# A change to a kernel

A Trainium2 kernel in raw Bass. Each change is traced through the code before it is run; then its result is given, and at the end why.

## The inputs

From the reference program:

~~~python
D_MODEL = 2048
BATCH = 1
SEQ = 256
DEPTH = 1
CHUNK = 64
LN_EPS = 1e-5
D_LRU = 1024
N_LRU_BLOCKS = 8
LRU_BLOCK = D_LRU // N_LRU_BLOCKS
CONV_W = 4
LRU_C = 8.0
N_HEADS = 8
HEAD_DIM = 128
D_ATT = N_HEADS * HEAD_DIM
N_IDX_HEADS = 16
IDX_DIM = 64
TOPK_MAX = 256
Q_BLOCK = 128
ROPE_THETA = 500000.0
ROT_ATT = HEAD_DIM // 4
ROT_IDX = IDX_DIM // 4
D_MIX = D_LRU + D_ATT
IN_SPLITS = (D_LRU, D_LRU, D_ATT, D_ATT, D_ATT, N_IDX_HEADS * IDX_DIM, IDX_DIM, N_IDX_HEADS)
D_IN = sum(IN_SPLITS)
PEER_HEADS = 8
N_KEYS = 128
N_EXPERTS = N_KEYS * N_KEYS
PEER_KEY_DIM = 256
PEER_TOPK = 16
TOK_BLOCK = 128
DEEPNORM_ALPHA = (2.0 * DEPTH) ** 0.25
DEEPNORM_BETA = (8.0 * DEPTH) ** -0.25
kernel_name = "hybrid_rglru_dsa_peer_deepnorm_adaln"
~~~

The reference program's inputs, by name, type and shape:

~~~text
x: float32 [1, 256, 2048]
c: float32 [1, 2048]
positions: int32 [1, 256]
w_ada: float32 [1, 2048, 12288]
b_ada: float32 [1, 12288]
w_in: float32 [1, 2048, 6224]
conv_w: float32 [1, 4, 1024]
conv_b: float32 [1, 1024]
w_rg_a: float32 [1, 8, 128, 128]
b_rg_a: float32 [1, 1024]
w_rg_x: float32 [1, 8, 128, 128]
b_rg_x: float32 [1, 1024]
lru_lambda: float32 [1, 1024]
k_idx_g: float32 [1, 64]
w_out: float32 [1, 2048, 2048]
ln1_g: float32 [1, 2048]
ln1_b: float32 [1, 2048]
w_pq: float32 [1, 2048, 2048]
peer_sub_keys: float32 [1, 8, 2, 128, 128]
peer_u: float32 [1, 16384, 2048]
peer_v: float32 [1, 16384, 2048]
ln2_g: float32 [1, 2048]
ln2_b: float32 [1, 2048]
~~~

## The kernel

This version passes the check below. Parts that the changes do not touch are left out, as marked.

~~~python
from contextlib import ExitStack
import numpy as np
import concourse.bass as bass
from concourse import mybir
ALU = mybir.AluOpType
ACT = mybir.ActivationFunctionType
AX = mybir.AxisListType
F32 = mybir.dt.float32
I32 = mybir.dt.int32
U32 = mybir.dt.uint32
P = 128
SEQ = 256
TB = SEQ // P
D = 2048
KT = D // P
D_LRU = 1024
NLT = D_LRU // P
CONV_W = 4
NH, HD = 8, 128
NI, ID = 16, 64
CHUNK = 64
TOPK = 64
D_IN = 2 * D_LRU + 3 * NH * HD + NI * ID + ID + NI
COL_Q, COL_QI, COL_KI = 2 * D_LRU, 2 * D_LRU + 3 * NH * HD, 2 * D_LRU + 3 * NH * HD + NI * ID
NT = D_IN - COL_Q
T_Q, T_K, T_V, T_QI, T_KI, T_WI = 0, 1024, 2048, 3072, 4096, 4160
PH, NK, PK = 8, 128, 16
EPS = 1e-5
ALPHA = 2.0 ** 0.25
ROPE_THETA = 500000.0
RA, RI = 16, 8
NF = RA + RI
NEG = -1.0e30
TAKEN = -3.0e38
PIECE_K = 4
NPIECE = KT // PIECE_K
CW = 512
RING = 3
ARING = 4
NGR = 8
FIRST_SLOT = RING
NPAIR = 4
DVE_ROWS = (2, 5, 8, 11)
PE_ROWS = tuple(k for k in range(PK) if k not in DVE_ROWS)
NPE = len(PE_ROWS)
NDIAG = 8
LO, HI = 0, 1
SH1, SC1, GT1, SH2, SC2, GT2 = range(6)
CHUNKS = [(w, c) for w, n in (("qi", 2), ("xl", 2), ("gl", 2), ("q", 2), ("k", 2), ("v", 2), ("wo", 4), ("pq", 4))
          for c in range(n)]
ADA = [(g, half) for g in (SH1, SC1, GT1, SC2, SH2, GT2) for half in range(2)]
ADA_PE = 1
PAIR_PIECES = 2 * NPIECE
_dve = [(i, n) for i in range(len(ADA)) if i != ADA_PE for n in range(PAIR_PIECES)]
ADA_PIECES = []
for _n in range(PAIR_PIECES):
    ADA_PIECES += _dve[3 * _n:3 * _n + 3] + [(ADA_PE, _n)]
ADA_PIECES += _dve[3 * PAIR_PIECES:]
ADA_POS = {piece: n for n, piece in enumerate(ADA_PIECES)}
_pairs = [i for i in range(len(ADA)) if i != ADA_PE]
ADA_SLOT = {i: n % 2 for n, i in enumerate(_pairs)}
ADA_BEFORE = {i: _pairs[n - 2] for n, i in enumerate(_pairs) if n >= 2}
JOBS = [("par", 0, "dve"), ("row", 0, "act")] + [("zt", i, "act") for i in range(4)]
JOBS += [("ada", 0, "dve"), ("row", 1, "act"), ("par", 1, "dve")] + [("ada", i, "dve") for i in range(1, 4)]
JOBS += [("kiwi", 0, "act"), ("qi", 0, "act"), ("qi", 1, "act"), ("ada", 4, "dve"), ("xl", 0, "act")]
JOBS += [("kit", 0, "act"), ("qit", 0, "act"), ("qit", 1, "act"), ("ada", 5, "dve"), ("xl", 1, "act"), ("ada", 6, "dve")]
JOBS += [("lg", i, "act") for i in range(6)]
JOBS += [("gl", 0, "act"), ("gl", 1, "act")] + [("gate", i, "act") for i in range(4)]
JOBS += [("ada", 7, "dve"), ("q", 0, "act"), ("ada", 8, "dve"), ("q", 1, "act"), ("ada", 9, "dve"), ("k", 0, "act"), ("ada", 10, "dve")]
JOBS += [("k", 1, "act"), ("v", 0, "act"), ("ada", 11, "dve")]
JOBS += [("qt", 0, "act"), ("qt", 1, "act"), ("kt", 0, "act"), ("kt", 1, "act")]
JOBS += [("at", 0, "dve"), ("at", 1, "dve"), ("at", 2, "dve"), ("v", 1, "act")]
JOBS += [("pt", 0, "act"), ("pt", 1, "act"), ("pv", 0, "act"), ("pt", 2, "act"), ("pv", 1, "act"), ("pv", 2, "act")]
JOBS += [("bc", (GT1, 0), "act"), ("bc", (GT1, 1), "act"), ("wo", 0, "dve")]
JOBS += [("bc", (SC2, 0), "act"), ("bc", (SC2, 1), "act"), ("wo", 1, "dve")]
JOBS += [("bc", (SH2, 0), "act"), ("bc", (SH2, 1), "act"), ("wo", 2, "dve"), ("wo", 3, "dve")]
JOBS += [("ut", 0, "act"), ("ut", 1, "act"), ("skt", 0, "act"), ("skt", 1, "act")]
JOBS += [("bc", (GT2, 0), "act"), ("bc", (GT2, 1), "act"), ("ut", 2, "act"), ("ut", 3, "act")]
JOBS += [("pq", "first", "act"), ("sc", "first", "act"), ("pq", 0, "act"), ("sc", 0, "act")]
for _c in range(1, 4):
    JOBS += [("pq", _c, "act"), ("sc", _c, "act")]
JOB_AT = {(kind, i): n for n, (kind, i, _) in enumerate(JOBS)}
JOB_ENG = [e for _, _, e in JOBS]
BC_SEEN = [i for k, i, _ in JOBS if k == "bc"]
PAR_C, PAR_BADA = 0, KT
PAR_CW, PAR_CB, PAR_BA, PAR_BX, PAR_LAM = 112, 144, 152, 160, 168
NPAR = 176
UNITS = [(0, 0, 8, P), (1, 0, 4, SEQ), (1, 4, 4, SEQ)]
LG_UNITS = [(0, 0, 8, P), (0, 8, 8, P)] + [(1, 4 * i, 4, SEQ) for i in range(4)]
class Steps:
    def __init__(self, eng, sem):
        self.eng, self.sem, self.n = eng, sem, 0
    def mark(self, ins):
        ins.then_inc(self.sem, 1)
        self.n += 1
    def settle(self):
        self.eng.wait_ge(self.sem, self.n)
    def restart(self):
        self.settle()
        self.eng.sem_clear(self.sem)
        self.n = 0
    def seq(self, ins):
        self.mark(ins)
        self.settle()
def lg_col(j, n, keys):
    return ((j % 2) * (n // 2) + j // 2) * keys
def take(eng, sem):
    eng.wait_ge(sem, 1)
    eng.sem_clear(sem)
def build_layer(nc, x, c, positions, w_ada, b_ada, w_in, conv_w, conv_b, w_rg_a, b_rg_a, w_rg_x, b_rg_x,
                lru_lambda, k_idx_g, w_out, ln1_g, ln1_b, w_pq, peer_sub_keys, peer_u, peer_v, ln2_g, ln2_b, out):
    ctx = ExitStack()
    with ctx:
        def sb(name, shape, dt=F32):
            return ctx.enter_context(nc.sbuf_tensor(name, shape, dt))
        def sem(name):
            return ctx.enter_context(nc.semaphore(name))
        arena = sb("arena", [P, 64 * 256])
        ring = arena[:, 0:RING * PIECE_K * CW].rearrange("p (s k n) -> p s k n", s=RING, k=PIECE_K)
        A0 = RING * PIECE_K * CW
        A1 = A0 + ARING * PIECE_K * CW
        aring = arena[:, A0:A1].rearrange("p (s k n) -> p s k n", s=ARING, k=PIECE_K)
        partial = arena[:, A1:A1 + 4 * CW].rearrange("p (a c n) -> p a c n", a=2, c=2)
        gathered = arena[:, :].rearrange("p (s d) -> p s d", s=NGR)
        xres = sb("xres", [P, TB, D])
        uT = sb("uT", [P, KT, SEQ])
        tokbuf = sb("tokbuf", [P, TB * NT])
        tok = tokbuf[:, 0:TB * NT].rearrange("p (b n) -> p b n", b=TB)
# ... lines 129 to 134 left out
        xc, rg, ig, th = (w.rearrange("p (n t) -> p n t", n=NLT) for w in work[1:5])
        w_tail = work[3][:, 0:KT * 80].rearrange("p (k n) -> p k n", k=KT)
        PT = work[2].rearrange("p (u n) -> p u n", u=2)
        qT, kT = (w.rearrange("p (h t) -> p h t", h=NH) for w in work[3:5])
# ... lines 139 to 142 left out
        BC_GT2 = 5
        concatT = sb("concatT", [P, KT, SEQ])
        qiT = concatT[:, NLT:KT, :]
        bc = work + [concatT[:, NLT:KT, :].rearrange("p n t -> p (n t)")]
        subkT = concatT[:, 0:NLT, :].rearrange("p n (a t) -> p (n a) t", a=2)
        sm = sb("sm", [P, 2, 1024])
        small = sb("small", [P, 1024])
        score = small[:, 0:TB * SEQ].rearrange("p (b s) -> p b s", b=TB)
        kdT = small[:, 512:768]
        kd = small[:, 768:1024].rearrange("p (b n) -> p b n", b=TB)
        cand = small[:, 0:256].rearrange("p (a c) -> p a c", a=PK)
        onehot = small[:, 256:512].rearrange("p (a c) -> p a c", a=PK)
        stage = small[:, 512:768].rearrange("p (a n) -> p a n", a=2)
        ident = sb("ident", [P, P])
        ones = sb("ones", [P, P])
        diag = sm[:, :, 512:1024].rearrange("p u (k n) -> p u k n", k=4)
        zeros = sm[:, 0, 0:512]
        ada_row = sm[0:1, 0, :]
        late = [w.rearrange("p (k n) -> p k n", k=PIECE_K) for w in work[2:5]]
        paramA, paramB = sm[:, 0, 0:P], sm[:, 1, 0:P]
        parT = sb("parT", [P, NPAR])
        sT = sb("sT", [P, KT])
        mod = sb("mod", [P, 6 * KT])
        pos_i = sb("pos_i", [P, TB], I32)
        posf = sb("posf", [P, TB])
        freq = sb("freq", [P, NF])
        ang = sb("ang", [P, TB, NF])
        ang2 = sb("ang2", [P, TB, NF])
        sin = sb("sin", [P, TB, NF])
        cos = sb("cos", [P, TB, NF])
        kig = sb("kig", [P, ID])
        st = sb("st", [P, 4, 6])
        st2 = sb("st2", [P, TB, 4, 6])
# ... lines 176 to 199 left out
        hk = sb("hk", [P, 2, PK])
        ropet = sm[:, :, :].rearrange("p u n -> p (u n)")
        ps = ctx.enter_context(nc.psum_tensor("ps", [P, NPAIR, 1024], F32))
        def scores_of(u):
            return sm[:, u, :] if u < 2 else work[1][:, 0:1024]
        piece_landed = [sem(f"piece_landed{i}") for i in range(RING)]
        pieces_used = sem("pieces_used")
# ... lines 207 to 211 left out
        psum_full = sem("psum_full")
        psum_freed = {"act": sem("psum_freed_by_act"), "dve": sem("psum_freed_by_dve")}
        x_landed = [sem(f"x_landed{i}") for i in range(TB)]
        params_landed = sem("params_landed")
# ... lines 216 to 229 left out
        zt_scaled = sem("zt_scaled")
# ... lines 231 to 265 left out
        SRC = {"qi": (w_in, COL_QI), "q": (w_in, COL_Q), "k": (w_in, COL_Q + 1024), "v": (w_in, COL_Q + 2048),
               "xl": (w_in, 0), "gl": (w_in, D_LRU), "wo": (w_out, 0), "pq": (w_pq, 0)}
        u_rows = peer_u[0]
        v_rows = peer_v[0]
        LATE = (len(CHUNKS) - 4) * NPIECE + RING
        def piece_place(n):
            if n < LATE:
                return ring[:, n % RING], piece_landed[n % RING], n // RING + 1
            n -= LATE
            return late[n % RING], late_landed[n % RING], n // RING + 1
        def await_piece_used(eng, n):
            if n % NPIECE == NPIECE - 1:
                await_job(eng, CHUNKS[n // NPIECE])
            else:
                eng.wait_ge(pieces_used, n - n // NPIECE + 1)
        def await_ada_used(eng, n):
            on_pe = [i == ADA_PE for i, _ in ADA_PIECES[0:n + 1]]
            used = on_pe.count(on_pe[n])
            if on_pe[n] and used % NPIECE == 0:
                await_job(eng, ("row", used // NPIECE - 1))
            elif on_pe[n]:
                eng.wait_ge(ada_multiplied, used - used // NPIECE)
            else:
                eng.wait_ge(ada_summed, used)
        def slot_of(k):
            return (k + FIRST_SLOT) % NGR
        def bank(name):
            return ps[:, JOB_AT[name] % NPAIR, :]
        def await_job(eng, name):
            eng.wait_ge(psum_full, JOB_AT[name] + 1)
        def await_taken(eng, name):
            n = JOB_AT[name]
            eng.wait_ge(psum_freed[JOB_ENG[n]], JOB_ENG[0:n + 1].count(JOB_ENG[n]))
        block = ctx.enter_context(nc.Block())
        @block.sync
        def _(sp_):
            for b in range(TB):
                sp_.dma_start(xres[:, b, :], x[0, b * P:(b + 1) * P, :]).then_inc(x_landed[b], 16)
            await_job(sp_, ("row", 1))
            n = 0
            for kind, col in CHUNKS:
                w, c0 = SRC[kind]
                for q in range(NPIECE):
                    if n == LATE:
                        sp_.wait_ge(z2_ready, TB)
                    elif LATE < n < LATE + RING:
                        sp_.wait_ge(u2_ready, TB)
                    elif n >= RING:
                        await_piece_used(sp_, n - RING)
                    place, landed, _ = piece_place(n)
                    src = w[0, q * PIECE_K * P:(q + 1) * PIECE_K * P, c0 + col * CW:c0 + (col + 1) * CW]
                    sp_.dma_start(place, src.rearrange("(k p) n -> p k n", p=P)).then_inc(landed, 16)
                    n += 1
            for b in range(TB):
                sp_.wait_ge(out_ready, b + 1)
                sp_.dma_start(out[0, b * P:(b + 1) * P, :], xres[:, b, :]).then_inc(out_landed, 16)
            sp_.wait_ge(out_landed, 16 * TB)
        @block.gpsimd
        def _(pool):
            g = nc.gpsimd
            def load_ada(n):
                if n >= ARING:
                    await_ada_used(pool, n - ARING)
                i, m = ADA_PIECES[n]
                (grp, half), cc, q = ADA[i], m // NPIECE, m % NPIECE
                c0 = grp * D + (2 * half + cc) * CW
                src = w_ada[0, q * PIECE_K * P:(q + 1) * PIECE_K * P, c0:c0 + CW]
                g.dma_start(aring[:, n % ARING], src.rearrange("(k p) n -> p k n", p=P)).then_inc(
                    ada_landed[n % ARING], 16)
# ... lines 335 to 337 left out
            steps.mark(g.memset(ident[:, :], 0.0))
            g.memset(ones[:, :], 1.0).then_inc(consts_ready, 1)
            for j in range(RA):
                f = float(np.float32(ROPE_THETA) ** (-np.float32(j) / np.float32(RA)))
# ... lines 342 to 351 left out
            def diagonals(vec):
                for i in range(2):
                    n = BC_SEEN.index((vec, i))
                    if n:
                        await_job(pool, ("bc", BC_SEEN[n - 1]))
                    j = vec * KT + 8 * i
                    cols = mod[:, j:j + 8].rearrange("p (u k) -> p u k", u=2).unsqueeze(3)
                    eye = ident[:, :].unsqueeze(1).unsqueeze(1)
                    g.tensor_tensor(diag, eye.to_broadcast([P, 2, 4, P]), cols.to_broadcast([P, 2, 4, P]),
                                    ALU.mult).then_inc(diag_built, 1)
            await_taken(pool, ("ada", len(ADA) - 1))
            await_job(pool, ("pt", 1))
            for vec in (GT1, SC2, SH2, GT2):
# ... lines 365 to 367 left out
            def gather_head(par, pace=False):
                take(pool, idx_ready)
                for use in range(4):
                    for i in range(NGR):
                        k, s = (use % 2) * NGR + i, slot_of(i)
                        if pace and use == 0 and s < RING:
                            await_piece_used(pool, LATE - 1)
                        if pace and use < 2:
                            n = LATE - 3 + k * (len(CHUNKS) * NPIECE - LATE + 3) // (PK + 4)
                            if n >= LATE:
                                await_piece_used(pool, n)
# ... lines 379 to 383 left out
                        ).then_inc(row_landed[s], 16)
            gather_head(0, pace=True)
            gather_head(1)
            for b in range(TB):
# ... lines 388 to 391 left out
        def _(act):
            s = nc.scalar
            steps = Steps(act, act_step)
            def free(ins):
                ins.then_inc(psum_freed["act"], 1)
            def row(v, n):
                return v.rearrange("l (r p) -> (l r) p", p=P)[0:n]
            act.dma_start(paramA[PAR_C:PAR_C + KT, :], c.rearrange("l (r p) -> (l r) p", p=P)).then_inc(c_landed, 16)
            act.dma_start(paramA[PAR_BADA:PAR_BADA + 96, :], row(b_ada, 96)).then_inc(c_landed, 16)
            act.dma_start(paramB[0:32, :], conv_w[0].rearrange("j (n p) -> (j n) p", p=P)).then_inc(params_landed, 16)
            for i, v in enumerate((conv_b, b_rg_a, b_rg_x, lru_lambda)):
                act.dma_start(paramB[32 + 8 * i:40 + 8 * i, :], row(v, 8)).then_inc(params_landed, 16)
            for b in range(TB):
                act.dma_start(pos_i[:, b:b + 1], positions[0, b * P:(b + 1) * P].unsqueeze(1)).then_inc(small_landed, 16)
            act.dma_start(kig[:, :], k_idx_g[0].partition_broadcast(P)).then_inc(small_landed, 16)
            await_taken(act, ("par", 0))
            s.activation(sT[:, :], parT[:, PAR_C:PAR_C + KT], ACT.Silu).then_inc(sT_ready, 1)
            for b in range(TB):
                act.wait_ge(var_ready, b + 1)
                s.activation(rstd[:, b:b + 1], rstd[:, b:b + 1], ACT.Sqrt).then_inc(std_ready, 1)
            def keep_row(i):
                await_job(act, ("row", i))
                free(s.copy(ada_row[:, i * CW:(i + 1) * CW], bank(("row", i))[0:1, 0:CW]))
            keep_row(0)
            for i in range(4):
                b, half = i // 2, i % 2
                await_job(act, ("zt", i))
                free(s.copy(uT[:, 8 * half:8 * half + 8, b * P:(b + 1) * P],
                            bank(("zt", i)).rearrange("p (k t) -> p k t", k=8)))
            keep_row(1)
            act.dma_start(w_tail, w_in[0, :, COL_KI:D_IN].rearrange("(k p) n -> p k n", p=P)).then_inc(tail_landed, 16)
            act.dma_start(gate_w[:, 0], w_rg_a[0].rearrange("n d e -> d n e")).then_inc(gates_landed, 16)
            act.dma_start(gate_w[:, 1], w_rg_x[0].rearrange("n d e -> d n e")).then_inc(gates_landed, 16)
            act.wait_ge(ang_ready, 1)
            s.activation(sin[:, :, :], ang[:, :, :], ACT.Sin).then_inc(sincos_ready, 1)
            s.activation(cos[:, :, :], ang2[:, :, :], ACT.Sin).then_inc(sincos_ready, 1)
            act.wait_ge(lam_exp, 1)
            s.activation(sp[:, 1, :], sp[:, 0, :], ACT.Exp).then_inc(lam_exp, 1)
            await_job(act, ("kiwi", 0))
            free(s.copy(tok[:, :, T_KI:NT],
                        bank(("kiwi", 0)).rearrange("p (b n) -> p b n", b=TB)[:, :, 0:80]))
            def keep(kind, cc, at):
                await_job(act, (kind, cc))
                free(s.copy(tok[:, :, at + cc * CW:at + (cc + 1) * CW],
                            bank((kind, cc)).rearrange("p (b n) -> p b n", b=TB)))
            for b in range(TB):
                act.wait_ge(var_ready, TB + b + 1)
# ... lines 439 to 441 left out
            def keep_xl(i):
                await_job(act, ("xl", i))
                free(s.copy(xlp[:, 4 * i:4 * i + 4, 3:3 + SEQ], bank(("xl", i)).rearrange("p (n t) -> p n t", n=4)))
            def keep_gl(i):
                await_job(act, ("gl", i))
                free(s.activation(concatT[:, 4 * i:4 * i + 4, :], bank(("gl", i)).rearrange("p (n t) -> p n t", n=4),
                                  ACT.Gelu_apprx_tanh))
            keep_xl(0)
            await_job(act, ("kit", 0))
            free(s.copy(kdT, bank(("kit", 0))[:, 0:SEQ]))
            for i in range(2):
                await_job(act, ("qit", i))
                free(s.copy(qiT[:, 4 * i:4 * i + 4, :], bank(("qit", i)).rearrange("p (h t) -> p h t", h=4)))
            keep_xl(1)
            for i, (b, h0, n, keys) in enumerate(LG_UNITS):
                await_job(act, ("lg", i))
                if i >= 2:
                    act.wait_ge(relu_used, i - 1)
                free(s.activation(sm[:, i % 2, :], bank(("lg", i)), ACT.Relu, scale=ID ** -0.5))
            keep_gl(0)
            keep_gl(1)
            for i in range(4):
                await_job(act, ("gate", i))
                pb = bank(("gate", i)).rearrange("p (n g t) -> p n g t", n=2, g=2)
                for j in range(2):
                    n = 2 * i + j
# ... lines 468 to 477 left out
            def broadcast_out(vec, slot):
                for i in range(2):
                    await_job(act, ("bc", (vec, i)))
                    free(s.copy(bc[slot][:, 1024 * i:1024 * (i + 1)], bank(("bc", (vec, i)))))
# ... lines 482 to 493 left out
            def exps(u):
                b, h0, n, keys = UNITS[u]
                act.wait_ge(scored_ready, u + 1)
                for h in range(n):
                    sl = scores_of(u)[:, h * keys:(h + 1) * keys]
                    s.activation(sl, sl, ACT.Exp, bias=amax[:, 8 * u + h:8 * u + h + 1],
                                 accum_out=asum[:, 8 * u + h:8 * u + h + 1]).then_inc(exp_ready, 1)
            def keep_p(u):
                await_job(act, ("pt", u))
                free(s.copy(PT[:, u % 2, :], bank(("pt", u))))
            def keep_y(u):
                b, h0, n, keys = UNITS[u]
                await_job(act, ("pv", u))
                free(s.copy(concatT[:, NLT + h0:NLT + h0 + n, b * P:(b + 1) * P],
                            bank(("pv", u))[:, 0:n * P].rearrange("p (h t) -> p h t", h=n)))
# ... lines 509 to 517 left out
            def broadcast_out(vec, slot):
                for i in range(2):
                    await_job(act, ("bc", (vec, i)))
                    free(s.copy(bc[slot][:, 1024 * i:1024 * (i + 1)], bank(("bc", (vec, i)))))
# ... lines 522 to 528 left out
            def deviation(b, i):
                act.wait_ge(var_ready, 2 * TB + 2 * b + i + 1)
                s.activation(rstd[:, b:b + 1], rstd[:, b:b + 1], ACT.Sqrt).then_inc(std_ready, 1)
            def modulated(i):
                b, half = i // 2, i % 2
                await_job(act, ("ut", i))
                for j in range(8):
                    k = 8 * half + j
                    ins = s.activation(uT[:, k, b * P:(b + 1) * P], bank(("ut", i))[:, j * P:(j + 1) * P], ACT.Identity,
                                       bias=mod[:, SH2 * KT + k:SH2 * KT + k + 1],
                                       scale=mod[:, SC2 * KT + k:SC2 * KT + k + 1])
                    if j < 7:
                        steps.mark(ins)
                free(ins)
# ... lines 543 to 555 left out
            def keep_queries(name, first, n):
                await_job(act, ("pq", name))
                free(s.copy(qpT[:, first:first + n, :],
                            bank(("pq", name))[:, 0:n * SEQ].rearrange("p (h t) -> p h t", h=n)))
                await_job(act, ("sc", name))
                free(s.copy(keyscore[:, :].rearrange("p (b n) -> p b n", b=TB)[:, :, P * first:P * (first + n)],
                            bank(("sc", name)).rearrange("p (b n) -> p b n", b=TB)[:, :, 0:n * P]))
            act.wait_ge(z2_ready, TB)
            keep_queries("first", 0, 2)
            await_taken(act, ("sc", "first"))
            s.copy(flat, keyscore[:, 0:256]).then_inc(stage_ready, 1)
            keep_queries(0, 2, 2)
            for i in range(1, 4):
# ... lines 569 to 572 left out
            act.wait_ge(peer_zeros, 1)
            s.copy(vsum[0].rearrange("p (a n) -> p a n", a=4), zeros.unsqueeze(1).to_broadcast([P, 4, 512])).then_inc(
                vsum_zeroed, 1)
            for b in range(TB):
                with act.Fori(0, PH // 2) as r:
                    for par in range(2):
                        it = r * 2 + (PH * b + par)
                        act.wait_ge(top_ready, it + 1)
                        s.activation(gexp[:, par, :], tops[:, par, :], ACT.Exp, bias=ntop[:, par:par + 1],
                                     accum_out=gsum[:, par:par + 1]).then_inc(gexp_ready, 1)
                        s.copy(flat, tokbuf[:, bass.ds(it * 256 + 256, 256)]).then_inc(stage_ready, 1)
                        act.wait_ge(dots_done, it + 1)
                        s.activation(gel[:, par, :], dots[:, par, :], ACT.Gelu_apprx_tanh).then_inc(gel_ready, 1)
# ... lines 586 to 593 left out
        def _(dve):
            v = nc.vector
            steps = Steps(dve, dve_step)
            norms = [0]
            def free(ins):
                ins.then_inc(psum_freed["dve"], 1)
            def normalise(b, dst, src, stats=None, gain=None, offset=None):
                w = src.shape[-1]
                parts = max(1, w // 512)
                if stats is None:
                    stats = st
                    for i in range(parts):
                        steps.mark(v.bn_stats(st[:, i, :], src[:, i * (w // parts):(i + 1) * (w // parts)]))
                    steps.settle()
                steps.seq(v.bn_aggr(mv[:, b, :], stats[:, 0:parts, :]))
                v.tensor_scalar(rstd[:, b:b + 1], mv[:, b, 1:2], EPS, None, ALU.add).then_inc(var_ready, 1)
                norms[0] += 1
                dve.wait_ge(std_ready, norms[0])
                steps.seq(v.reciprocal(rstd[:, b:b + 1], rstd[:, b:b + 1]))
                if gain is not None:
                    steps.seq(v.scalar_tensor_tensor(out=dst, in0=src, scalar=mv[:, b, 0:1], in1=gain,
                                                     op0=ALU.subtract, op1=ALU.mult))
                    return v.scalar_tensor_tensor(out=dst, in0=dst, scalar=rstd[:, b:b + 1], in1=offset,
                                                  op0=ALU.mult, op1=ALU.add)
                return v.tensor_scalar(dst, src, mv[:, b, 0:1], rstd[:, b:b + 1], ALU.subtract, ALU.mult)
            def channel_params(i, c0, n):
                await_job(dve, ("par", i))
                free(v.tensor_copy(parT[:, c0:c0 + n], bank(("par", i))[:, 0:n]))
            def ada_sums(i):
                dve.wait_ge(sT_ready, 1)
                if i in ADA_BEFORE:
                    await_job(dve, ("ada", ADA_BEFORE[i]))
                for cc in range(2):
                    acc = partial[:, ADA_SLOT[i], cc, :]
                    for k in range(KT):
                        n = ADA_POS[i, cc * NPIECE + k // PIECE_K]
                        w = aring[:, n % ARING, k % PIECE_K, :]
                        if k % PIECE_K == 0:
                            dve.wait_ge(ada_landed[n % ARING], 16 * (n // ARING + 1))
                        if k == 0:
                            ins = v.tensor_scalar(acc, w, sT[:, k:k + 1], None, ALU.mult)
                        else:
                            ins = v.scalar_tensor_tensor(out=acc, in0=w, scalar=sT[:, k:k + 1], in1=acc,
                                                         op0=ALU.mult, op1=ALU.add)
                        if k % PIECE_K == PIECE_K - 1:
                            ins.then_inc(ada_summed, 1)
                            await_ada_used(dve, n)
                        else:
                            steps.seq(ins)
            def ada_out(i):
                group, half = ADA[i]
                j = group * KT + 8 * half
                await_job(dve, ("ada", i))
                free(v.scalar_tensor_tensor(out=mod[:, j:j + 8], in0=bank(("ada", i))[:, 0:8],
                                            scalar=0.0 if group in (SH1, SH2) else 1.0,
                                            in1=parT[:, PAR_BADA + j:PAR_BADA + j + 8], op0=ALU.add, op1=ALU.add))
                await_taken(dve, ("ada", i))
            channel_params(0, 0, 112)
            ada_sums(0)
            for b in range(TB):
                dve.wait_ge(x_landed[b], 16)
                normalise(b, z[:, b, :], xres[:, b, :]).then_inc(z_ready, 1)
            ada_sums(2)
            await_taken(dve, ("par", 0))
            ada_out(0)
            ada_sums(3)
            channel_params(1, 112, 64)
            ada_out(1)
            ada_out(2)
            ada_out(3)
            await_taken(dve, ("zt", 3))
            for k in range(KT):
                v.tensor_scalar(uT[:, k, :], uT[:, k, :], mod[:, SC1 * KT + k:SC1 * KT + k + 1],
                                mod[:, SH1 * KT + k:SH1 * KT + k + 1], ALU.mult, ALU.add).then_inc(zt_scaled, 1)
            await_taken(dve, ("par", 1))
            TWO_PI = 2.0 * np.pi
            C1 = 6.28125
            C2 = 0.00193500518798828125
            C3 = float(TWO_PI - C1 - C2)
            ROUND = 1.5 * 2.0 ** 23
            dve.wait_ge(small_landed, 48)
            dve.wait_ge(consts_ready, 1 + NF + 2)
            steps.seq(v.tensor_copy(posf[:, :], pos_i[:, :]))
# ... lines 677 to 699 left out
            NTERM = 9
# ... lines 701 to 816 left out
            def attention_scores(u):
                b, h0, n, keys = UNITS[u]
                await_job(dve, ("at", u))
                sc = scores_of(u).rearrange("p (h k) -> p h k", h=n)
                mx = amax[:, 8 * u:8 * u + n]
                free(v.scalar_tensor_tensor(out=sc, in0=bank(("at", u)).rearrange("p (h k) -> p h k", h=n),
                                            scalar=HD ** -0.5,
                                            in1=score[:, b, 0:keys].unsqueeze(1).to_broadcast([P, n, keys]),
                                            op0=ALU.mult, op1=ALU.add))
                await_taken(dve, ("at", u))
                steps.seq(v.tensor_reduce(mx, sc, AX.X, ALU.max))
                v.tensor_scalar(mx, mx, -1.0, None, ALU.mult).then_inc(scored_ready, 1)
            def probabilities(u):
                b, h0, n, keys = UNITS[u]
                dve.wait_ge(exp_ready, sum(w[2] for w in UNITS[0:u + 1]))
                tot = asum[:, 8 * u:8 * u + n]
                steps.seq(v.reciprocal(tot, tot))
                sc = scores_of(u).rearrange("p (h k) -> p h k", h=n)
                v.tensor_tensor(sc, sc, tot.unsqueeze(2).to_broadcast([P, n, keys]), ALU.mult).then_inc(prob_ready, 1)
            for u in range(len(UNITS)):
                attention_scores(u)
            for u in range(len(UNITS)):
                probabilities(u)
            def residual(cc):
                await_job(dve, ("wo", cc))
                sl = slice(cc * CW, (cc + 1) * CW)
                pb = bank(("wo", cc)).rearrange("p (b n) -> p b n", b=TB)
                tmp = sm[:, :, 0:CW]
                free(v.tensor_tensor(tmp, pb, bc[BC_GT1][:, sl].unsqueeze(1).to_broadcast([P, TB, CW]), ALU.mult))
                await_taken(dve, ("wo", cc))
                steps.seq(v.scalar_tensor_tensor(out=xres[:, :, sl], in0=xres[:, :, sl], scalar=ALPHA, in1=tmp,
                                                 op0=ALU.mult, op1=ALU.add))
                for b in range(TB):
                    steps.mark(v.bn_stats(st2[:, b, cc, :], xres[:, b, sl]))
# ... lines 851 to 907 left out
            def finish(b):
                if b == 0:
                    await_taken(dve, ("bc", (GT2, 1)))
                    dve.wait_ge(ln2_landed, 32)
                steps.seq(v.tensor_tensor(vsum[b], vsum[b], bc[BC_GT2], ALU.mult))
                steps.seq(v.scalar_tensor_tensor(out=xres[:, b, :], in0=xres[:, b, :], scalar=ALPHA, in1=vsum[b],
                                                 op0=ALU.mult, op1=ALU.add))
                dve.wait_ge(y_ready, b + 1)
                y = ps[:, 2 * b:2 * b + 2, :].rearrange("p a n -> p (a n)")
                steps.seq(v.tensor_tensor(u2[:, b, :], y, bc[BC_GT2], ALU.mult))
                steps.seq(v.tensor_tensor(xres[:, b, :], xres[:, b, :], u2[:, b, :], ALU.add))
                normalise(b, xres[:, b, :], xres[:, b, :], gain=bc[BC_G], offset=bc[BC_B]).then_inc(out_ready, 1)
            route(0, 0)
            for b in range(TB):
# ... lines 922 to 924 left out
                with dve.Fori(0, PH // 2) as r:
                    for par in range(2):
# ... lines 927 to 943 left out
                        for n, k in enumerate(DVE_ROWS):
                            slot = slot_of(k)
                            dve.wait_ge(row_landed[slot], it * 64 + (32 + 16 * (k // NGR + 1)))
                            v.scalar_tensor_tensor(out=vsum[b], in0=gathered[:, slot, :], scalar=hk[:, par, k:k + 1],
                                                   in1=vsum[b], op0=ALU.mult, op1=ALU.add).then_inc(vsum_added, 1)
                            dve.wait_ge(vsum_added, it * len(DVE_ROWS) + (n + 1))
                            dve.sem_inc(slot_free[slot], 1)
                    steps.restart()
                finish(b)
        @block.tensor
        def _(pe):
            t = nc.tensor
            piece = [0]
            def ada_total(i):
                out_ = start_job(("ada", i))
                await_ada_used(pe, ADA_POS[i, PAIR_PIECES - 1])
                for j in range(8):
                    last = t.matmul(out_[:, j:j + 1], partial[:, ADA_SLOT[i], j // 4, j % 4 * P:(j % 4 + 1) * P],
                                    ones[:, 0:1], start=True, stop=True)
                last.then_inc(psum_full, 1)
            def start_job(name):
                n = JOB_AT[name]
                if n >= NPAIR:
                    await_taken(pe, (JOBS[n - NPAIR][0], JOBS[n - NPAIR][1]))
                return bank(name)
            def stream(name, step):
                out_ = start_job(name)
                for q in range(NPIECE):
                    n = piece[0]
                    place, landed, count = piece_place(n)
                    pe.wait_ge(landed, 16 * count)
                    for kk in range(PIECE_K):
                        last = step(out_, q * PIECE_K + kk, place[:, kk, :])
                    last.then_inc(psum_full if q == NPIECE - 1 else pieces_used, 1)
                    piece[0] += 1
            def token_step(act_T):
                def step(out_, k, w):
                    for b in range(TB):
                        last = t.matmul(out_[:, b * CW:(b + 1) * CW], act_T[:, k, b * P:(b + 1) * P], w,
                                        start=(k == 0), stop=(k == KT - 1))
                    return last
                return step
            def channel_step(out_, k, w):
                for j in range(4):
                    last = t.matmul(out_[:, j * SEQ:(j + 1) * SEQ], w[:, j * P:(j + 1) * P], uT[:, k, :],
                                    start=(k == 0 and j % 2 == 0), stop=(k == KT - 1), skip_group_check=True)
                return last
            def transposes(name, tiles, rows=P):
                out_ = start_job(name)
                for j, tile_ in enumerate(tiles):
                    n = tile_.shape[0]
                    last = t.transpose(out_[:, j * P:j * P + n], tile_, ident[0:n, 0:n])
                last.then_inc(psum_full, 1)
            def token_transposes(name, col, i):
                transposes(name, [tok[:, b, col + (4 * i + j) * P:col + (4 * i + j + 1) * P]
                                  for j in range(4) for b in range(TB)])
            pe.wait_ge(consts_ready, 1 + NF + 1)
            pe.wait_ge(c_landed, 32)
            transposes(("par", 0), [paramA[0:112, :]])
            def ada_row_of(cc):
                out_ = start_job(("row", cc))
                for q in range(NPIECE):
                    n = ADA_POS[ADA_PE, cc * NPIECE + q]
                    pe.wait_ge(ada_landed[n % ARING], 16 * (n // ARING + 1))
                    for kk in range(PIECE_K):
                        k = q * PIECE_K + kk
                        last = t.matmul(out_[0:1, 0:CW], sT[:, k:k + 1], aring[:, n % ARING, kk, :],
                                        start=(k == 0), stop=(k == KT - 1))
                    last.then_inc(ada_multiplied if q < NPIECE - 1 else psum_full, 1)
            pe.wait_ge(sT_ready, 1)
            ada_row_of(0)
            for i in range(4):
                b, half = i // 2, i % 2
                pe.wait_ge(z_ready, b + 1)
                transposes(("zt", i), [z[:, b, (8 * half + k) * P:(8 * half + k + 1) * P] for k in range(8)])
            ada_total(0)
            ada_row_of(1)
            pe.wait_ge(params_landed, 16 * 5)
            transposes(("par", 1), [paramB[0:64, :]])
            out_ = start_job(("ada", ADA_PE))
            await_taken(pe, ("row", 1))
            for j in range(8):
                last = t.matmul(out_[:, j:j + 1], ada_row[:, j * P:(j + 1) * P], ones[0:1, 0:1], start=True, stop=True)
            last.then_inc(psum_full, 1)
            ada_total(2)
            ada_total(3)
            pe.wait_ge(zt_scaled, KT)
            pe.wait_ge(tail_landed, 16)
            out_ = start_job(("kiwi", 0))
            for b in range(TB):
                for k in range(KT):
                    last = t.matmul(out_[:, b * CW:b * CW + 80], uT[:, k, b * P:(b + 1) * P], w_tail[:, k, :],
                                    start=(k == 0), stop=(k == KT - 1))
            last.then_inc(psum_full, 1)
            stream(("qi", 0), token_step(uT))
            stream(("qi", 1), token_step(uT))
            ada_total(4)
            stream(("xl", 0), channel_step)
            pe.wait_ge(kd_ready, 2)
            transposes(("kit", 0), [kd[:, b, :] for b in range(TB)])
            pe.wait_ge(qi_roped, 1)
            token_transposes(("qit", 0), T_QI, 0)
            token_transposes(("qit", 1), T_QI, 1)
            ada_total(5)
            stream(("xl", 1), channel_step)
            ada_total(6)
            await_taken(pe, ("kit", 0))
            await_taken(pe, ("qit", 1))
            for i, (b, h0, n, keys) in enumerate(LG_UNITS):
                out_ = start_job(("lg", i))
                for j in range(n):
                    h = h0 + j
                    p0 = ID * (h % 2)
                    o = lg_col(j, n, keys)
                    last = t.matmul(out_[:, o:o + keys], qiT[p0:p0 + ID, h // 2, b * P:(b + 1) * P],
                                    kdT[p0:p0 + ID, 0:keys], start=True, stop=True)
                last.then_inc(psum_full, 1)
            stream(("gl", 0), channel_step)
            stream(("gl", 1), channel_step)
            pe.wait_ge(gates_landed, 32)
            for i in range(4):
                out_ = start_job(("gate", i))
                pe.wait_ge(xc_ready, 2 * i + 2)
                for j in range(2):
                    for w in range(2):
                        o = (2 * j + w) * SEQ
                        last = t.matmul(out_[:, o:o + SEQ], gate_w[:, w, 2 * i + j, :], xc[:, 2 * i + j, :],
                                        start=True, stop=True)
                last.then_inc(psum_full, 1)
            ada_total(7)
            stream(("q", 0), token_step(uT))
            ada_total(8)
            stream(("q", 1), token_step(uT))
            ada_total(9)
            stream(("k", 0), token_step(uT))
            ada_total(10)
            stream(("k", 1), token_step(uT))
            stream(("v", 0), token_step(uT))
# ... lines 1082 to 1086 left out
            for u, (b, h0, n, keys) in enumerate(UNITS):
                out_ = start_job(("at", u))
                await_taken(pe, ("kt", 1))
                for j in range(n):
                    last = t.matmul(out_[:, j * keys:(j + 1) * keys], qT[:, h0 + j, b * P:(b + 1) * P],
                                    kT[:, h0 + j, 0:keys], start=True, stop=True)
                last.then_inc(psum_full, 1)
            stream(("v", 1), token_step(uT))
            def turn(u):
                if u == 2:
                    await_job(pe, ("pv", 0))
                pe.wait_ge(prob_ready, u + 1)
                transposes(("pt", u), [scores_of(u)[:, j * P:(j + 1) * P] for j in range(8)])
            def attend(u):
                b, h0, n, keys = UNITS[u]
                out_ = start_job(("pv", u))
                await_taken(pe, ("pt", u))
                await_taken(pe, ("v", 1))
                for j in range(n):
                    for i in range(keys // P):
                        last = t.matmul(out_[:, j * P:(j + 1) * P],
                                        tok[:, i, T_V + (h0 + j) * HD:T_V + (h0 + j + 1) * HD],
                                        PT[:, u % 2, j * keys + i * P:j * keys + (i + 1) * P],
                                        start=(i == 0), stop=(i == keys // P - 1))
                last.then_inc(psum_full, 1)
            turn(0)
            turn(1)
# ... lines 1114 to 1117 left out
            def broadcast(vec):
                for i in range(2):
                    out_ = start_job(("bc", (vec, i)))
                    pe.wait_ge(diag_built, BC_SEEN.index((vec, i)) + 1)
                    for u in range(2):
                        last = t.matmul(out_[:, u * 512:(u + 1) * 512], ones[:, :],
                                        diag[:, u].rearrange("p k n -> p (k n)"), start=True, stop=True)
                    last.then_inc(psum_full, 1)
            broadcast(GT1)
            pe.wait_ge(lru_done, 1)
# ... lines 1128 to 1134 left out
            def turn_z2(b):
                pe.wait_ge(z2_ready, b + 1)
                for half in range(2):
                    transposes(("ut", 2 * b + half),
                               [u2[:, b, (8 * half + k) * P:(8 * half + k + 1) * P] for k in range(8)])
# ... lines 1140 to 1146 left out
            def half_chunk(name, tiles, last_use):
                out_ = start_job(name)
                n0 = CHUNKS.index(("pq", 0)) * NPIECE
                for q in range(NPIECE):
# ... lines 1151 to 1157 left out
                    if q == NPIECE - 1:
                        last.then_inc(psum_full, 1)
                    elif last_use:
                        last.then_inc(pieces_used, 1)
                    if last_use:
                        piece[0] += 1
            def sub_key_scores(name, first, n):
                out_ = start_job(("sc", name))
                await_taken(pe, ("pq", name))
                for b in range(TB):
                    for j in range(n):
                        hp = first + j
                        last = t.matmul(out_[:, (4 * b + j) * P:(4 * b + j + 1) * P], qpT[:, hp, b * P:(b + 1) * P],
                                        subkT[:, hp, :], start=True, stop=True)
                last.then_inc(psum_full, 1)
            half_chunk(("pq", "first"), (0, 1), False)
            sub_key_scores("first", 0, 2)
# ... lines 1175 to 1181 left out
            for b in range(TB):
# ... lines 1183 to 1203 left out
                t.matmul(y[:, 0:512], ones[:, :], zeros, start=False, stop=True,
                         skip_group_check=True).then_inc(y_ready, 1)
_INS = ["x", "c", "positions", "w_ada", "b_ada", "w_in", "conv_w", "conv_b", "w_rg_a", "b_rg_a", "w_rg_x", "b_rg_x",
        "lru_lambda", "k_idx_g", "w_out", "ln1_g", "ln1_b", "w_pq", "peer_sub_keys", "peer_u", "peer_v", "ln2_g",
        "ln2_b"]
def kernel(**inputs):
# ... lines 1210 to 1213 left out
    for name in _INS:
        a = np.ascontiguousarray(inputs[name])
        arrays[f"in_{name}_dram"] = a
        args.append(nc.dram_tensor(f"in_{name}_dram", a.shape, mybir.dt.from_np(a.dtype), kind="ExternalInput").ap())
    args.append(nc.dram_tensor("out_dram", (1, SEQ, D), F32, kind="ExternalOutput").ap())
# ... lines 1219 to 1222 left out
~~~

## The check

Each version is built for the chip and then run in the instruction-level simulator with its race detector on. The run must end, and the outputs must be finite and agree with the reference within bounds. A version can fail by a data race, a semaphore race, a deadlock, NaN or inf, wrong values, a read of memory that it has not written, or a refusal by the build. The simulator fills memory that was never written with NaN and refuses most reads of bytes that still belong to an earlier tile.

## Change 1, to the kernel above

~~~diff
--- before.py
+++ after.py
@@ -49,19 +49,18 @@
 CHUNKS = [(w, c) for w, n in (("qi", 2), ("xl", 2), ("gl", 2), ("q", 2), ("k", 2), ("v", 2), ("wo", 4), ("pq", 4))
           for c in range(n)]
 ADA = [(g, half) for g in (SH1, SC1, GT1, SC2, SH2, GT2) for half in range(2)]
-ADA_PE = 1
+ADA_PE = (1, 3)
 PAIR_PIECES = 2 * NPIECE
-_dve = [(i, n) for i in range(len(ADA)) if i != ADA_PE for n in range(PAIR_PIECES)]
-ADA_PIECES = []
-for _n in range(PAIR_PIECES):
-    ADA_PIECES += _dve[3 * _n:3 * _n + 3] + [(ADA_PE, _n)]
-ADA_PIECES += _dve[3 * PAIR_PIECES:]
+_dve = [(i, n) for i in range(len(ADA)) if i not in ADA_PE for n in range(PAIR_PIECES)]
+_pe = [(i, n) for i in ADA_PE for n in range(PAIR_PIECES)]
+ADA_PIECES = [piece for both in zip(_dve, _pe) for piece in both] + _dve[len(_pe):]
 ADA_POS = {piece: n for n, piece in enumerate(ADA_PIECES)}
-_pairs = [i for i in range(len(ADA)) if i != ADA_PE]
+_pairs = [i for i in range(len(ADA)) if i not in ADA_PE]
 ADA_SLOT = {i: n % 2 for n, i in enumerate(_pairs)}
 ADA_BEFORE = {i: _pairs[n - 2] for n, i in enumerate(_pairs) if n >= 2}
-JOBS = [("par", 0, "dve"), ("row", 0, "act")] + [("zt", i, "act") for i in range(4)]
-JOBS += [("ada", 0, "dve"), ("row", 1, "act"), ("par", 1, "dve")] + [("ada", i, "dve") for i in range(1, 4)]
+JOBS = [("par", 0, "dve"), ("row", 0, "act"), ("row", 1, "act")] + [("zt", i, "act") for i in range(4)]
+JOBS += [("ada", 0, "dve"), ("ada", 1, "dve"), ("row", 2, "act"), ("row", 3, "act"), ("par", 1, "dve")]
+JOBS += [("ada", 2, "dve"), ("ada", 3, "dve")]
 JOBS += [("kiwi", 0, "act"), ("qi", 0, "act"), ("qi", 1, "act"), ("ada", 4, "dve"), ("xl", 0, "act")]
 JOBS += [("kit", 0, "act"), ("qit", 0, "act"), ("qit", 1, "act"), ("ada", 5, "dve"), ("xl", 1, "act"), ("ada", 6, "dve")]
 JOBS += [("lg", i, "act") for i in range(6)]
@@ -157,7 +156,7 @@
         ones = sb("ones", [P, P])
         diag = sm[:, :, 512:1024].rearrange("p u (k n) -> p u k n", k=4)
         zeros = sm[:, 0, 0:512]
-        ada_row = sm[0:1, 0, :]
+        ada_row = sm[0:1, :, :].rearrange("p u (c n) -> p (u c) n", c=2)
         late = [w.rearrange("p (k n) -> p k n", k=PIECE_K) for w in work[2:5]]
         paramA, paramB = sm[:, 0, 0:P], sm[:, 1, 0:P]
         parT = sb("parT", [P, NPAR])
@@ -279,7 +278,7 @@
             else:
                 eng.wait_ge(pieces_used, n - n // NPIECE + 1)
         def await_ada_used(eng, n):
-            on_pe = [i == ADA_PE for i, _ in ADA_PIECES[0:n + 1]]
+            on_pe = [i in ADA_PE for i, _ in ADA_PIECES[0:n + 1]]
             used = on_pe.count(on_pe[n])
             if on_pe[n] and used % NPIECE == 0:
                 await_job(eng, ("row", used // NPIECE - 1))
@@ -301,7 +300,7 @@
         def _(sp_):
             for b in range(TB):
                 sp_.dma_start(xres[:, b, :], x[0, b * P:(b + 1) * P, :]).then_inc(x_landed[b], 16)
-            await_job(sp_, ("row", 1))
+            await_job(sp_, ("row", 3))
             n = 0
             for kind, col in CHUNKS:
                 w, c0 = SRC[kind]
@@ -411,14 +410,16 @@
                 s.activation(rstd[:, b:b + 1], rstd[:, b:b + 1], ACT.Sqrt).then_inc(std_ready, 1)
             def keep_row(i):
                 await_job(act, ("row", i))
-                free(s.copy(ada_row[:, i * CW:(i + 1) * CW], bank(("row", i))[0:1, 0:CW]))
+                free(s.copy(ada_row[:, i, :], bank(("row", i))[0:1, 0:CW]))
             keep_row(0)
+            keep_row(1)
             for i in range(4):
                 b, half = i // 2, i % 2
                 await_job(act, ("zt", i))
                 free(s.copy(uT[:, 8 * half:8 * half + 8, b * P:(b + 1) * P],
                             bank(("zt", i)).rearrange("p (k t) -> p k t", k=8)))
-            keep_row(1)
+            keep_row(2)
+            keep_row(3)
             act.dma_start(w_tail, w_in[0, :, COL_KI:D_IN].rearrange("(k p) n -> p k n", p=P)).then_inc(tail_landed, 16)
             act.dma_start(gate_w[:, 0], w_rg_a[0].rearrange("n d e -> d n e")).then_inc(gates_landed, 16)
             act.dma_start(gate_w[:, 1], w_rg_x[0].rearrange("n d e -> d n e")).then_inc(gates_landed, 16)
@@ -656,9 +657,8 @@
             ada_sums(2)
             await_taken(dve, ("par", 0))
             ada_out(0)
-            ada_sums(3)
+            ada_out(1)
             channel_params(1, 112, 64)
-            ada_out(1)
             ada_out(2)
             ada_out(3)
             await_taken(dve, ("zt", 3))
@@ -1000,38 +1000,43 @@
             pe.wait_ge(consts_ready, 1 + NF + 1)
             pe.wait_ge(c_landed, 32)
             transposes(("par", 0), [paramA[0:112, :]])
-            def ada_row_of(cc):
-                out_ = start_job(("row", cc))
+            def ada_row_of(i):
+                out_ = start_job(("row", i))
                 for q in range(NPIECE):
-                    n = ADA_POS[ADA_PE, cc * NPIECE + q]
+                    n = ADA_POS[ADA_PE[i // 2], i % 2 * NPIECE + q]
                     pe.wait_ge(ada_landed[n % ARING], 16 * (n // ARING + 1))
                     for kk in range(PIECE_K):
                         k = q * PIECE_K + kk
                         last = t.matmul(out_[0:1, 0:CW], sT[:, k:k + 1], aring[:, n % ARING, kk, :],
                                         start=(k == 0), stop=(k == KT - 1))
                     last.then_inc(ada_multiplied if q < NPIECE - 1 else psum_full, 1)
+            def turn_rows(u):
+                out_ = start_job(("ada", ADA_PE[u]))
+                await_taken(pe, ("row", 2 * u + 1))
+                for j in range(8):
+                    last = t.matmul(out_[:, j:j + 1], ada_row[:, 2 * u + j // 4, j % 4 * P:(j % 4 + 1) * P],
+                                    ones[0:1, 0:1], start=True, stop=True)
+                last.then_inc(psum_full, 1)
             pe.wait_ge(sT_ready, 1)
             ada_row_of(0)
+            ada_row_of(1)
             for i in range(4):
                 b, half = i // 2, i % 2
                 pe.wait_ge(z_ready, b + 1)
                 transposes(("zt", i), [z[:, b, (8 * half + k) * P:(8 * half + k + 1) * P] for k in range(8)])
             ada_total(0)
-            ada_row_of(1)
+            turn_rows(0)
+            ada_row_of(2)
+            ada_row_of(3)
             pe.wait_ge(params_landed, 16 * 5)
             transposes(("par", 1), [paramB[0:64, :]])
-            out_ = start_job(("ada", ADA_PE))
-            await_taken(pe, ("row", 1))
-            for j in range(8):
-                last = t.matmul(out_[:, j:j + 1], ada_row[:, j * P:(j + 1) * P], ones[0:1, 0:1], start=True, stop=True)
-            last.then_inc(psum_full, 1)
             ada_total(2)
-            ada_total(3)
-            pe.wait_ge(zt_scaled, KT)
+            turn_rows(1)
             pe.wait_ge(tail_landed, 16)
             out_ = start_job(("kiwi", 0))
-            for b in range(TB):
-                for k in range(KT):
+            for k in range(KT):
+                pe.wait_ge(zt_scaled, k + 1)
+                for b in range(TB):
                     last = t.matmul(out_[:, b * CW:b * CW + 80], uT[:, k, b * P:(b + 1) * P], w_tail[:, k, :],
                                     start=(k == 0), stop=(k == KT - 1))
             last.then_inc(psum_full, 1)
~~~

### Trace

1. The diff in order.
 - Constants: `ADA_PE = (1, 3)`, and `ADA_PIECES` becomes a strict alternation of DVE and PE pieces. `_pairs`, `ADA_SLOT` and `ADA_BEFORE` follow, and `JOBS` gains `row` 2 and 3 and is reordered.
 - `ada_row` becomes a view of `sm[0:1, :, :]`, four rows of 512.
 - `await_ada_used`: membership test. SP waits for `("row", 3)`.
 - ACT: `keep_row` indexes a row, with four calls in place of two.
 - DVE: `ada_sums(3)` goes and `ada_out(1)` moves up.
 - PE: `ada_row_of(i)`, new `turn_rows(u)`, new order, and `kiwi` loops k outside b with a wait per k.

2. Piece order. `_dve` holds 10 × 8 = 80 pieces and `_pe` holds 16. Positions 0 to 31 alternate: evens are pairs 0 and 2, odds are pairs 1 and 3. Position 32 is piece (4, 0). In the old list 24 DVE plus 8 PE pieces also filled 32, so the later positions are unchanged. `_pairs` is 0, 2, 4, 5, ...; slots are 0:0, 2:1, 4:0; `ADA_BEFORE[4]` is 0 and `ADA_BEFORE[5]` is 2. Slot 0 is rewritten by `ada_sums(4)` only after `await_job(("ada", 0))`, whose PE matmuls were its readers.

3. Counts in `await_ada_used`. PE piece 1 (position 1) waits `ada_multiplied` ≥ 1. Piece 4 (position 7) goes to `("row", 0)`. Piece 9 (position 17) waits 9 − 2 = 7, which is three from row 0, three from row 1 and the first from row 2. Piece 16 (position 31) goes to `("row", 3)`. DVE pieces: position 30 is the sixteenth, `ada_summed` ≥ 16. All agree with the increments.

4. Job order. The indices are par0 0, row0 1, row1 2, zt0–3 3–6, ada0 7, ada1 8, row2 9, row3 10, par1 11, ada2 12, ada3 13, kiwi 14. PE issues exactly this sequence. ACT frees row0, row1, zt0–3, row2, row3, kiwi. DVE frees par0, ada0, ada1, par1, ada2, ada3. Every cumulative count fits. Banks from kiwi on shift by two, and `bank(name)` is derived from `JOB_AT`, so names stay matched.

5. Can the smaller supply of DVE pieces lock the ring? `ada_sums(0)` reads positions 0 to 14. Load 13 waits for use of 9, which is row1's first piece; PE reaches row1 (index 2, below `NPAIR`) with no bank wait. ACT sits in its `var_ready` waits until DVE normalises, which comes after `ada_sums(0)`, and nothing in row0 or row1 needs ACT. Then `ada_sums(2)` reads 16 to 30. Load 21 waits for use of 17, row2's first piece. Row2 waits for zt2 taken and row3 for zt3 taken, both ACT frees that need only z. `par` 1 waits for ada0 taken, which DVE does after `ada_sums(2)`; that needs row3's first pieces, issued before par1. `turn_rows(1)` waits for row2 and row3 taken. No cycle appears.

6. `ada_out(1)` moved before `channel_params(1)`: it reads `parT[:, PAR_BADA + 8:...]`, written by `channel_params(0)` and covered by `await_taken(dve, ("par", 0))`. That closes.

7. The `kiwi` loop. The two groups lie at columns 0 and 512 of the pair, which are separate 2 KiB banks, so interleaving them does not clear each other's written bits; the Trainium skill says a starting matmul clears only the bank it writes. `zt_scaled` ≥ k + 1 matches one increment per k in DVE order, and the last trip reaches 16 = `KT`. That is sound.

8. `turn_rows` operands. `ada_row[:, 2u + j // 4, 128 columns]` is [1, 128] at partition 0 against `ones[0:1, 0:1]`, output [128, 1]. The merge `(u c)` is legal: u steps 1024 and c steps 512. The shapes hold.

9. Which bytes does `ada_row` now cover? Rows 0 and 1 are `sm[0, 0, 0:1024]`, as before. Row 2 is `sm[0, 1, 0:512]` and row 3 is `sm[0, 1, 512:1024]`. The unchanged line is `paramA, paramB = sm[:, 0, 0:P], sm[:, 1, 0:P]`. So row 2 overlaps `paramB[0, 0:128]`, 512 bytes of partition 0. That row holds the first 128 values of `conv_w` at j = 0, written by `act.dma_start(paramB[0:32, :], ...)`. The old `ada_row` never entered `sm[:, 1]`. For `paramA` the overlap with row 0 closes: par0 is index 0, `keep_row(0)` waits `psum_full` ≥ 2, and the Trainium skill states that matmuls complete in program order.

10. Who reads `paramB`, and when? `transposes(("par", 1), [paramB[0:64, :]])` now stands after `ada_row_of(2)` and `ada_row_of(3)`. `keep_row(2)` waits `psum_full` ≥ 10, met when row2 ends, two jobs before par1. So ACT may write `sm[0, 1, 0:512]` before PE reads `paramB[0, 0:128]`.

11. Does any wait order that copy against that read? Before the transpose PE passes three waits after row2: zt3 taken (ACT's sixth free, before `keep_row(2)`, which is its seventh), `params_landed` ≥ 80 (DMA only), and ada0 taken (a DVE free). DVE's path to that free goes through `sT_ready`, `ada_landed`, `x_landed`, `std_ready`, `psum_full` and par0; none carries the free of row2. Pool's loads wait on PE and DVE. The first PE wait that includes `keep_row(2)` is in `turn_rows(1)`, after the transpose. The write and read are unordered.

12. The DMA side is open as well. `params_landed` is awaited by PE alone, after row3. ACT issued that DMA, but issue is not completion, and `psum_full` ≥ 10 comes before PE's wait. So the DMA's write of `paramB[0]` and ACT's copy of row 2 are also unordered writes to the same bytes.

13. Value effect: the copy usually lands before the transpose, so `parT` would take ada sums in place of convolution weights for one column. That harm is finite and appears only at the output, far later than the conflicting accesses.

14. Weighing: the ring, job counts, banks and `kiwi` hold. The certain fault is the overlap of `ada_row` row 2 with `paramB`, with neither the DMA write nor the transpose read ordered against ACT's copy. No schedule supplies the missing edge, so the race detector should report it first; corrupted convolution weights are the fallback outcome.

Verdict before the run: it fails with a data race (chance of passing: 3 in 100).

### Result

The version failed with a data race.

~~~text
RaceCondition: Single-core race (core 0)
WRITE(sm) without proper synchronization with prior op WRITE(sm) that updates params_landed to 16, but this WRITE only waited on params_landed >= 0. The prior op is SDMA packets on HWDGE queue of Activation (qActDynamicHW) engines 0,1,2,3,4,5,6,7,8,9,10,11,12,13,14,15 (#2 on engine 0).
Prior Instruction I-1468 : ACT DMACopy out=[dt.float32@sm_set+1024:[[2048, 32], [1, 128]]] in=[dt.float32@in_conv_w_dram_set:[[128, 32], [1, 128]]] queue=qActDynamicHW mode=Copy oob_is_err=True cce_op=AluOpType.bypass single_packet=False ant_dge_precooked=True  update:S[params_landed]+=16
Current Instruction I-1495 : ACT TensorCopy wait:S[psum_full]>=10 out=[dt.float32@sm_set+1024:[[2048, 1], [1, 512]]] in=[dt.float32@ps_set+1024:[[4096, 1], [1, 512]]]  update:S[psum_freed_by_act]++1
~~~

## Trying a fix

Steps 9 and 12 found it: the `conv_w` DMA at `sm_set+1024` ([2048, 32], [1, 128]) meets `keep_row(2)`, which waits only `psum_full`>=10. The repair must spare `paramB`: rows 2 and 3 can reuse rows 0 and 1, which `turn_rows(0)` (job 8) has read by then.

~~~diff
--- before.py
+++ after.py
@@ -157,5 +157,5 @@
         diag = sm[:, :, 512:1024].rearrange("p u (k n) -> p u k n", k=4)
         zeros = sm[:, 0, 0:512]
-        ada_row = sm[0:1, :, :].rearrange("p u (c n) -> p (u c) n", c=2)
+        ada_row = sm[0:1, 0, :].rearrange("p (c n) -> p c n", c=2)
         late = [w.rearrange("p (k n) -> p k n", k=PIECE_K) for w in work[2:5]]
         paramA, paramB = sm[:, 0, 0:P], sm[:, 1, 0:P]
@@ -411,5 +411,5 @@
             def keep_row(i):
                 await_job(act, ("row", i))
-                free(s.copy(ada_row[:, i, :], bank(("row", i))[0:1, 0:CW]))
+                free(s.copy(ada_row[:, i % 2, :], bank(("row", i))[0:1, 0:CW]))
             keep_row(0)
             keep_row(1)
@@ -1015,5 +1015,5 @@
                 await_taken(pe, ("row", 2 * u + 1))
                 for j in range(8):
-                    last = t.matmul(out_[:, j:j + 1], ada_row[:, 2 * u + j // 4, j % 4 * P:(j % 4 + 1) * P],
+                    last = t.matmul(out_[:, j:j + 1], ada_row[:, j // 4, j % 4 * P:(j % 4 + 1) * P],
                                     ones[0:1, 0:1], start=True, stop=True)
                 last.then_inc(psum_full, 1)
~~~

All four rows now stay in `sm[0, 0, :]`, clear of `paramB`. The new risk is reuse: `keep_row(2)` and `keep_row(3)` wait `psum_full` of 10 and 11, past job 8, whose matmuls read rows 0 and 1 after both copies were freed. `turn_rows(1)` still waits for row 3 taken. No count or job moves. A second fault in the reordered piece ring or in left-out lines that use `sm` remains possible but unlikely. Chance of passing: 88 in 100.

The patched version passed the check.

The run confirms that no reported race remains and that reusing rows 0 and 1 gives right values; the patched version was not run on a chip. It cures the fault: `keep_row` no longer touches `paramB`, and no wait was added. It gives up only separate storage for the two pairs of rows, and no overlap, since row 2 already follows job 8 on PE. Moving job `("par", 1)` to just before row 2 would not do by itself. Row 3 would become job 11 and wait for `("ada", 0)` to be taken. DVE frees that only after `ada_sums(2)`, whose piece at position 30 is loaded after load 29, and load 29 waits for row 3's first piece, at position 25. That is a deadlock.

## Why change 1 failed

The deciding rule is the Trainium skill's DMA page: a DMA has landed only when its completion semaphore has its full count, so ACT's having issued the load earlier orders nothing. The only printed wait on `params_landed` stands on PE after `ada_row_of(3)`, and the copy's own wait is met before it. Before the change `ada_row` was `sm[0:1, 0, :]`, which never touches `paramB`, so no order between load and copy was needed.

A chip could be harmed: by the same rule a late load could overwrite ada sums, and a copy that lands between the load and the transpose corrupts the convolution weights (not run).

The trace in hindsight. The forecast was right. Step 9 decided it by finding row 2 over `paramB[0, 0:128]`, and step 12 named the reported pair, the DMA's write against ACT's copy. Step 11's "three waits" is an undercount: `ada_row_of(3)` also passes four `ada_landed` waits, but Pool's loads wait only on PE and DVE, so its conclusion holds. Step 5's "nothing in row0 or row1 needs ACT" is also too broad: PE first waits for `sT_ready`, which ACT signals before its `var_ready` waits, so no lock follows. Step 11's unordered transpose read is a second conflict from the same overlap; the message does not name it, and the patched version removes it too, since rows 2 and 3 leave `sm[:, 1]`. The patched version keeps the piece order, the job order, the DVE order and the `kiwi` loop, which bears out steps 4, 5 and 7 for the simulator only.

To carry over. When a scratch view is widened over a shared buffer, list every other view of the added bytes. Check that the new write is ordered after each earlier DMA into them has landed, for instance by a wait on its completion semaphore or by a chain of waits that includes one, and after each read that still needs the old bytes.
